# A change to a kernel

A Trainium2 kernel in raw Bass. Each change is traced through the code before it is run; then its result is given, and at the end why.

## The inputs

From the reference program:

~~~python
D_MODEL = 1024
BATCH = 1
SEQ = 512
DEPTH = 1
ATT_HEADS = 8
ATT_KV_HEADS = 2
ATT_HEAD_DIM = 128
ATT_GROUP = ATT_HEADS // ATT_KV_HEADS
ROPE_THETA = 500000.0
ROPE_FRACTION = 4
IDX_HEADS = 4
IDX_DIM = 64
TOPK_MAX = 256
Q_BLOCK = 128
SSM_EXPAND = 2
SSM_D_INNER = SSM_EXPAND * D_MODEL
SSM_HEAD_DIM = 64
SSM_HEADS = SSM_D_INNER // SSM_HEAD_DIM
SSM_GROUPS = 4
SSM_STATE = 128
SSM_CONV = 4
SSM_CHUNK = 128
N_BRANCHES = 2
EPS = 1e-6
ATT_Q_DIM = ATT_HEADS * ATT_HEAD_DIM
ATT_KV_DIM = ATT_KV_HEADS * ATT_HEAD_DIM
ATT_ROT_DIM = ATT_HEAD_DIM // ROPE_FRACTION
IDX_ROT_DIM = IDX_DIM // ROPE_FRACTION
SSM_CONV_DIM = SSM_D_INNER + 2 * SSM_GROUPS * SSM_STATE
IN_SPLITS = (ATT_Q_DIM, ATT_KV_DIM, ATT_KV_DIM, ATT_Q_DIM, IDX_HEADS * IDX_DIM, IDX_DIM, IDX_HEADS,
             SSM_D_INNER, SSM_CONV_DIM, SSM_HEADS, N_BRANCHES * D_MODEL)
IN_DIM = sum(IN_SPLITS)
CHUNK = 64
ATTN_HEAD_DIM = 64
ATTN_WIDTH = D_MODEL // 2
ATTN_HEADS = ATTN_WIDTH // ATTN_HEAD_DIM
def setup_inputs(seed=0):
    out = dict(first_inputs(seed))
    for name, value in second_inputs(seed + 1).items():
        if name != "x":
            out[name + "_2"] = value
    return out
def setup_inputs(seed=0):
    import zlib
    import numpy as np
    out = dict(_drawn_inputs(seed))
    spreads = {}
    factors = {'ada_b': 5.642,
     'q_norm_g': 8.0,
     'k_norm_g': 8.0,
     'idx_k_ln_g': 8.0,
     'idx_k_ln_b': 8.0,
     'conv_b': 8.0,
     'd_skip': 4.357,
     'ssm_norm_g': 2.681,
     'norm1_gain_2': 7.149,
     'attn_q_gain_2': 8.0,
     'attn_k_gain_2': 8.0,
     'attn_out_gain_2': 64.0,
     'dn_a_log_2': 3.39,
     'dn_out_gain_2': 22.613,
     'norm2_gain_2': 38.056,
     'peer_query_gain_2': 36.248,
     'attn_rel_bias_2': 4.335}
    for name, (base, spread) in spreads.items():
        noise = np.random.default_rng([zlib.crc32(name.encode()), seed]).standard_normal(out[name].shape)
        drawn = base * np.exp(spread * noise) if base else spread * noise
        out[name] = jnp.asarray(drawn.astype(out[name].dtype))
    for name, factor in factors.items():
        out[name] = (out[name] * factor).astype(out[name].dtype)
    return out
~~~

## The kernel

This version passes the check below. Parts that the changes do not touch are left out, as marked.

~~~python
import math
from contextlib import ExitStack
import concourse.bass as bass
from concourse import mybir
import numpy as np
F32 = mybir.dt.float32
I32 = mybir.dt.int32
U32 = mybir.dt.uint32
ALU = mybir.AluOpType
ACT = mybir.ActivationFunctionType
AX = mybir.AxisListType.X
P = 128
D = 1024
KD = D // P
T = 512
# ... lines 16 to 28 left out
BH, BD = 8, 64
DH, CH = 4, 64
RH, RK, NKEY = 8, 16, 128
# ... lines 32 to 36 left out
ROWS = [("q_norm_g", 128), ("k_norm_g", 128), ("idx_k_ln_g", 64), ("idx_k_ln_b", 64), ("d_skip", 32),
        ("attn_q_gain_2", 64), ("attn_k_gain_2", 64), ("gate2_b", 1024), ("rel_far", 8)]
# ... lines 39 to 42 left out
def offsets(table):
    at, out = 0, {}
    for name, n in table:
        out[name] = (at, n)
        at += n
    return out, at
# ... lines 49 to 67 left out
COL_AT, NCOL = offsets(COLS)
ROW_AT, NROW = offsets(ROWS)
CONST_AT, NCONST = offsets(CONSTS)
class Signal:
    def __init__(self, ctx, nc, name):
        self.sem = ctx.enter_context(nc.semaphore(name))
        self.n = 0
def post(eng, ins, sig):
    ins.then_inc(sig.sem, 1)
    sig.n += 1
    eng.wait_ge(sig.sem, sig.n)
class Kernel:
    depth = KD
    def __init__(self, nc, ctx, dram, out):
        self.nc, self.ctx, self.dram, self.out = nc, ctx, dram, out
        sb = self.keep
        self.consts = sb("consts", [P, NCONST])
        self.cols = sb("cols", [P, NCOL])
        self.rows = sb("rows", [P, NROW])
        self.xT = sb("xT", [P, KD, T])
        self.hT = sb("hT", [P, KD, T])
        self.mod1 = sb("mod1", [P, 24])
        self.mod2 = sb("mod2", [P, 48])
        self.gate2 = sb("gate2", [P, D])
        self.ring = [sb(f"ring{i}", [P, KD, 512]) for i in range(SLOTS)]
        self.bank = [ctx.enter_context(nc.psum_tensor(f"bank{i}", [P, 512], F32)) for i in range(8)]
        self.vstep = Signal(ctx, nc, "vector_step")
        self.astep = Signal(ctx, nc, "scalar_step")
        self.gstep = Signal(ctx, nc, "gpsimd_step")
        self.loaded = [ctx.enter_context(nc.semaphore(f"weights_loaded{i}")) for i in range(SLOTS)]
        self.used = Signal(ctx, nc, "weights_used")
        self.output_stored = ctx.enter_context(nc.semaphore("output_stored"))
        self.issued = 0
        self.chunks = self.weight_chunks()
        self.modulation = Modulation(self)
    def keep(self, name, shape, dt=F32):
        return self.ctx.enter_context(self.nc.sbuf_tensor(name, shape, dt))
    def const(self, name, n=None, p=P):
        at, w = CONST_AT[name]
        return self.consts[0:p, at:at + (n or w)]
    def col(self, name, i=0, n=1, p=P):
        at, _ = COL_AT[name]
        return self.cols[0:p, at + i:at + i + n]
    def row(self, name, p=P):
        at, w = ROW_AT[name]
        return self.rows[0:p, at:at + w]
    def weight_chunks(self):
        flat = self.dram["weights"]
        at, out = 0, []
        for name, c, k0, n in WEIGHT_CHUNKS:
            out.append((name, c, k0, flat[at:at + D * n].rearrange("(p k n) -> p k n", p=P, n=n), n))
            at += D * n
# ... lines 120 to 131 left out
class Modulation:
    def __init__(self, k):
        self.k = k
        self.silu_c = k.keep("silu_c", [P, 2, 8])
        self.gs = [find(k, "ada_w", 0, 3072), find(k, "w_ada_2", 0, 6144)]
        self.steps = [(which, i, g) for which in range(2) for i, g in enumerate(self.gs[which])]
        self.row_in = k.ctx.enter_context(k.nc.semaphore("mod_row_copied"))
        self.turned = k.ctx.enter_context(k.nc.semaphore("mod_row_turned"))
        self.columns_in = k.ctx.enter_context(k.nc.semaphore("mod_columns_copied"))
# ... lines 141 to 184 left out
def load_norm_stage(k):
    nc, d, m = k.nc, k.dram, k.modulation
    act_squares = (1, 3, 5, 7)
    with ExitStack() as ctx:
# ... lines 189 to 216 left out
        def _(act):
# ... lines 218 to 226 left out
            post(act, act.activation(rstd[:], k.bank[4][:], ACT.Sqrt, bias=k.const("eps"), scale=1.0 / D), rooted)
            m.on_scalar(act, steps[:needed])
            act.wait_ge(shifted, 1)
            for i in range(KD):
                act.wait_ge(scaled, i + 1)
                last = act.activation(k.hT[:, i, :], k.hT[:, i, :], ACT.Identity, bias=k.mod1[:, i:i + 1],
                                      scale=gs[:, i:i + 1])
# ... lines 234 to 257 left out
        def _(dve):
# ... lines 259 to 266 left out
            post(dve, dve.reciprocal(rstd[:], rstd[:]), k.vstep)
# ... lines 268 to 271 left out
            post(dve, dve.tensor_tensor(k.mod1[:, 0:ready], k.mod1[:, 0:ready], k.col("ada_b", 0, ready), ALU.add), k.vstep)
            post(dve, dve.tensor_scalar(gs[:], k.mod1[:, 8:8 + KD], 1.0, None, ALU.add), k.vstep)
            dve.tensor_tensor(gs[:], gs[:], k.col("norm_g", 0, KD), ALU.mult).then_inc(shifted, 1)
            dve.wait_ge(m.columns_in, len(steps))
            post(dve, dve.tensor_tensor(k.mod1[:, ready:], k.mod1[:, ready:], k.col("ada_b", ready, 24 - ready), ALU.add),
                 k.vstep)
def norm_stage(k, name, gain, mod, shift, scale):
    nc = k.nc
    act_squares, pool_scales = (1, 3, 5, 7), (2, 4, 7)
    with ExitStack() as ctx:
        sq = ctx.enter_context(nc.sbuf_tensor(f"{name}_squares", [P, KD, T], F32))
        rstd = ctx.enter_context(nc.sbuf_tensor(f"{name}_rstd", [P, T], F32))
        gs = ctx.enter_context(nc.sbuf_tensor(f"{name}_gain", [P, KD], F32))
# ... lines 285 to 293 left out
        def _(dve):
# ... lines 295 to 297 left out
            post(dve, dve.tensor_scalar(gs[:], mod[:, scale:scale + KD], 1.0, None, ALU.add), k.vstep)
            post(dve, dve.tensor_tensor(gs[:], gs[:], k.col(gain, 0, KD), ALU.mult), k.vstep)
# ... lines 300 to 319 left out
        def _(act):
# ... lines 321 to 323 left out
            post(act, act.activation(rstd[:], k.bank[0][:], ACT.Sqrt, bias=k.const("eps"), scale=1.0 / D), rooted)
            by_vector = 0
            for i in range(KD):
# ... lines 327 to 331 left out
                last = act.activation(k.hT[:, i, :], k.hT[:, i, :], ACT.Identity, bias=mod[:, shift + i:shift + i + 1],
                                      scale=gs[:, i:i + 1])
            post(act, last, k.astep)
class Projection:
    def __init__(self, k, ctx, name, plan, banks=range(8), ring=None, width=T):
        self.k, self.banks, self.plan, self.width = k, list(banks), plan, width
        self.ring = k if ring is None else ring
        self.done = ctx.enter_context(k.nc.semaphore(f"{name}_product"))
        self.freed = Signal(ctx, k.nc, f"{name}_freed")
        self.made = self.taken = self.n_blocks = 0
        self.there, self.ends = [], []
        count = 0
        for kind, gs, _, _ in plan:
            outs = self._outs(kind, gs)
            self.n_blocks += outs * len(gs)
            for i in range(outs):
                self.ends.append(self.n_blocks - outs + i)
                if i == outs - 1:
                    self.there.append((self.ring.used.sem, gs[-1] + 1))
                else:
                    count += 1
                    self.there.append((self.done, count))
# ... lines 354 to 357 left out
    def tick(self, out, span):
# ... lines 359 to 368 left out
    def blocks(self, pe, items=None):
        ring = self.ring
        for kind, gs, fixed, part in (self.plan if items is None else self.plan[items]):
            outs = self._outs(kind, gs)
            held = [None] * outs
            for which, g in enumerate(gs):
# ... lines 375 to 395 left out
        sem, value = self.there[self.taken]
# ... lines 397 to 403 left out
def find(k, name, c0, n, k0=0):
    return [g for g, (w, c, kk, _, _) in enumerate(k.chunks) if w == name and c0 <= c < c0 + n and kk == k0]
def attention_projection_stage(k, t):
    nc = k.nc
    with ExitStack() as ctx:
# ... lines 409 to 419 left out
        def _(act):
            for c, (dst, c0, n) in enumerate([(t.q, 0, 512), (t.q, 512, 512), (t.kv, 0, 512), (t.ix, 0, IDX_COLS)]):
# ... lines 422 to 429 left out
def rotate(k, dve, x, cos, sin, tmp, half, heads):
# ... lines 431 to 434 left out
    post(dve, dve.tensor_tensor(a, x1, c, ALU.mult), k.vstep)
    post(dve, dve.tensor_tensor(b, x2, s, ALU.mult), k.vstep)
    post(dve, dve.tensor_tensor(e, x2, c, ALU.mult), k.vstep)
    post(dve, dve.tensor_tensor(f, x1, s, ALU.mult), k.vstep)
    post(dve, dve.tensor_tensor(x1, a, b, ALU.subtract), k.vstep)
    post(dve, dve.tensor_tensor(x2, e, f, ALU.add), k.vstep)
def attention_rotary_stage(k, t):
    nc, d = k.nc, k.dram
    with ExitStack() as ctx:
# ... lines 444 to 478 left out
        def _(dve):
            def v(ins):
                post(dve, ins, k.vstep)
# ... lines 482 to 514 left out
            for x4, at, heads, gain in ((q4, 0, AH, "q_norm_g"), (k4, 32, AKV, "k_norm_g")):
                r = rstd[:, at:at + NT * heads].rearrange("p (t h) -> p t h", t=NT)
                v(dve.tensor_tensor(x4, x4, bc(r, 3, [P, NT, heads, P]), ALU.mult))
                g = k.row(gain).unsqueeze(1).unsqueeze(1).broadcast_to([P, NT, heads, P])
                v(dve.tensor_tensor(x4, x4, g, ALU.mult))
            v(dve.tensor_tensor(ki, ki, bc(rstd[:, 40:44], 2, [P, NT, 64]), ALU.mult))
            v(dve.tensor_tensor(ki, ki, bc(k.row("idx_k_ln_g"), 1, [P, NT, 64]), ALU.mult))
            v(dve.tensor_tensor(ki, ki, bc(k.row("idx_k_ln_b"), 1, [P, NT, 64]), ALU.add))
# ... lines 523 to 532 left out
        def _(act):
# ... lines 534 to 538 left out
            post(act, act.activation(rstd[:], ssum[:], ACT.Sqrt, bias=k.const("eps"), scale=1.0 / P), rooted)
            m.on_scalar(act, steps[2:])
            for n, dst in enumerate([t.qT[:, h, :] for h in range(AH)] + [t.kT[:, h, :] for h in range(AKV)]
# ... lines 542 to 547 left out
        def _(pe):
# ... lines 549 to 556 left out
            for n, src in enumerate(srcs):
# ... lines 558 to 562 left out
def selection_stage(k, t):
    nc = k.nc
    with ExitStack() as ctx:
# ... lines 566 to 588 left out
        def _(pe):
            for i in range(1, NT):
# ... lines 591 to 593 left out
                for h in range(IH):
                    p0 = 64 * (h % 2)
                    pe.matmul(k.bank[h][:, 0:w], t.qiT[p0:p0 + 64, h // 2, i * P:(i + 1) * P],
                              t.kiT[p0:p0 + 64, 0:w], start=True, stop=True).then_inc(logits, 1)
# ... lines 598 to 613 left out
        def _(dve):
            def v(ins):
                post(dve, ins, k.vstep)
# ... lines 617 to 619 left out
            for i in range(1, NT):
                w = (i + 1) * P
                for h in range(IH):
# ... lines 623 to 626 left out
                    else:
                        ins = dve.scalar_tensor_tensor(score[:, 0:w], relu[:, h, 0:w], wh, score[:, 0:w],
                                                       ALU.mult, ALU.add)
                        post(dve, ins, summed if h == IH - 1 else k.vstep)
# ... lines 631 to 648 left out
            at, _w = ROW_AT["gate2_b"]
            for half in range(2):
                v(dve.tensor_tensor(k.gate2[:, half * 512:(half + 1) * 512], k.bank[4 + 2 * half][:],
                                    k.rows[:, at + half * 512:at + (half + 1) * 512], ALU.add))
def attention_stage(k, t):
    nc = k.nc
    scale = float(P) ** -0.5
    with ExitStack() as ctx:
        def sb(name, shape):
            return ctx.enter_context(nc.sbuf_tensor(name, shape, F32))
        s_at, p_at = [0, P, 3 * P, 6 * P], [0, 4 * P, 7 * P, 9 * P]
        s = sb("scores", [P, 2, 10 * P])
# ... lines 661 to 663 left out
        scored = ctx.enter_context(nc.semaphore("scores_made"))
        read = Signal(ctx, nc, "scores_read")
# ... lines 666 to 668 left out
        flipped = ctx.enter_context(nc.semaphore("probs_flipped"))
# ... lines 670 to 675 left out
        def _(pe):
            def scores(h):
                for i in range(NT):
                    if h > 0:
                        pe.wait_ge(read.sem, NT * (h - 1) + i + 1)
                    w = (i + 1) * P
                    pe.matmul(k.bank[i][:, 0:w], t.qT[:, h, i * P:w], t.kT[:, h // 4, 0:w],
                              start=True, stop=True).then_inc(scored, 1)
            scores(0)
            scores(1)
            for h in range(AH):
                for i in range(NT):
# ... lines 688 to 690 left out
                    for j in range(i + 1):
                        b, c = place[j]
                        c += (i - j) * P
                        last = pe.transpose(k.bank[b][:, c:c + P], s[:, h % 2, s_at[i] + j * P:s_at[i] + (j + 1) * P], k.const("ident"))
                last.then_inc(flipped, 1)
                if h + 2 < AH:
                    scores(h + 2)
# ... lines 698 to 705 left out
        def _(dve):
            def softmax_in(h):
                for i in range(NT):
                    w = (i + 1) * P
                    dve.wait_ge(scored, NT * h + i + 1)
                    if h >= 2:
                        dve.wait_ge(flipped, h - 1)
                    post(dve, dve.scalar_tensor_tensor(s[:, h % 2, s_at[i]:s_at[i] + w], k.bank[i][:, 0:w], scale,
                                                       t.madd[:, i, 0:w], ALU.mult, ALU.add), read)
                    post(dve, dve.tensor_reduce(top[:, h % 2, i:i + 1], s[:, h % 2, s_at[i]:s_at[i] + w], AX, ALU.max, negate=True), topped)
            def softmax_out(h):
                dve.wait_ge(exped.sem, NT * (h + 1))
                post(dve, dve.reciprocal(den[:, h % 2, :], den[:, h % 2, :]), k.vstep)
                for i in range(NT):
                    w = (i + 1) * P
                    post(dve, dve.tensor_scalar(s[:, h % 2, s_at[i]:s_at[i] + w], s[:, h % 2, s_at[i]:s_at[i] + w], den[:, h % 2, i:i + 1],
# ... lines 722 to 725 left out
            softmax_in(0)
            softmax_in(1)
            for h in range(AH):
# ... lines 729 to 731 left out
                if h + 2 < AH:
                    softmax_in(h + 2)
            gate(AH - 1)
        @block.scalar
        def _(act):
            def exps(h):
                for i in range(NT):
# ... lines 739 to 742 left out
                    post(act, act.activation(s[:, h % 2, s_at[i]:s_at[i] + w], s[:, h % 2, s_at[i]:s_at[i] + w], ACT.Exp,
                                             bias=top[:, h % 2, i:i + 1], accum_out=den[:, h % 2, i:i + 1]), exped)
            exps(0)
            exps(1)
            for h in range(AH):
                act.wait_ge(flipped, h + 1)
# ... lines 749 to 800 left out
def ssm_projection_stage(k, t):
    nc = k.nc
    with ExitStack() as ctx:
# ... lines 804 to 828 left out
        def _(act):
# ... lines 830 to 836 left out
            for j in range(24):
                sem, value = pj.there[j + 1]
                act.wait_ge(sem, value)
                post(act, act.activation(t.xbcT[:, j, :], k.bank[(j + 1) % 8][:], ACT.Identity,
                                         bias=k.col("conv_b", j), scale=k.col("conv_w", 3 * 24 + j)), first_tap)
# ... lines 842 to 847 left out
        def _(dve):
            def v(ins):
                post(dve, ins, k.vstep)
# ... lines 851 to 870 left out
            for j in range(24):
                bank = pj.next(dve)
                dve.wait_ge(first_tap.sem, j + 1)
                for back in (1, 2, 3):
# ... lines 875 to 877 left out
                    post(dve, ins, convolved if back == 3 else k.vstep)
                dve.sem_inc(pj.freed.sem, 1)
                pj.freed.n += 1
def ssd_stage(k, t):
    nc = k.nc
    HG = SH // SG
    with ExitStack() as ctx:
# ... lines 885 to 936 left out
        def _(sp):
# ... lines 938 to 941 left out
            for n, (g, c) in enumerate(units):
# ... lines 943 to 1019 left out
        def _(act):
# ... lines 1021 to 1038 left out
            def root(n):
# ... lines 1040 to 1044 left out
                a(act.activation(mine, mine, ACT.Ln, bias=k.const("eps"), scale=1.0 / 512))
                post(act, act.activation(mine, mine, ACT.Exp, scale=-0.5), rooted)
            def store(n):
                g, c = units[n]
                act.wait_ge(back, n + 1)
                for j in range(4):
                    ins = act.activation(t.xbcT[:, 4 * g + j, c * P:(c + 1) * P], k.bank[7][:, j * P:(j + 1) * P],
                                         ACT.Copy, scale=k.col("ssm_norm_g", 4 * g + j))
# ... lines 1053 to 1075 left out
        def _(dve):
            def v(ins):
                post(dve, ins, k.vstep)
# ... lines 1079 to 1129 left out
        def _(pool):
            def p(ins):
                post(pool, ins, k.gstep)
            def front(n):
# ... lines 1134 to 1139 left out
                pool.tensor_tensor(skip[:], x3, bc(k.row("d_skip")[:, hs], 2, tall), ALU.mult)
# ... lines 1141 to 1208 left out
def second_projection_stage(k, t):
    nc, d = k.nc, k.dram
    with ExitStack() as ctx:
        xa, neg, e, u, ln = (cut(t.arena, 19968 + 512 * n, T, p=DH) for n in range(5))
        sq = cut(t.arena, 22528, NT * 512)
        rb, ssum = cut(t.arena, 24576, 384, p=BH), cut(t.arena, 24960, 2, NT * BH)
# ... lines 1215 to 1235 left out
        def _(sp):
# ... lines 1237 to 1242 left out
            near = bass.AP(tensor=rel.tensor, offset=0, ap=[[1, P], [384, BH], [1, 256]])
            sp.dma_start(t.near[:], near).then_inc(t.near_in, 16)
# ... lines 1245 to 1255 left out
        def _(act):
# ... lines 1257 to 1267 left out
            for dst in (t.qa, t.ka, t.va):
# ... lines 1269 to 1271 left out
                if dst is t.ka:
                    act.wait_ge(squares_summed.sem, 2)
                    post(act, act.activation(ssum[:], ssum[:], ACT.Sqrt, bias=k.const("eps"), scale=1.0 / BD), rooted)
            for j in range(12):
# ... lines 1276 to 1279 left out
                post(act, act.activation(tap[:, j % 2, :], raw[:, j % 2, :], ACT.Copy,
                                         scale=k.col("dn_conv_w_2", 3 * 12 + j)), tapped)
# ... lines 1282 to 1290 left out
        def _(dve):
            def v(ins):
                post(dve, ins, k.vstep)
            v(dve.memset(ones[:], 1.0))
            dve.wait_ge(bias_in, 16)
            post(dve, dve.tensor_copy(rb[:, 0:127], rb[:, 127:128].broadcast_to([BH, 127])), padded)
# ... lines 1297 to 1313 left out
            for w, x in enumerate((t.qa, t.ka)):
# ... lines 1315 to 1317 left out
                ins = dve.tensor_reduce(ssum[:, w, :], sq[:].rearrange("p (a d) -> p a d", d=BD), AX, ALU.add)
# ... lines 1319 to 1321 left out
            for w, (x, gain) in enumerate(((t.qa, "attn_q_gain_2"), (t.ka, "attn_k_gain_2"))):
                x3 = x[:].rearrange("p t (h d) -> p (t h) d", h=BH)
                v(dve.tensor_tensor(x3, x3, bc(ssum[:, w, :], 2, [P, NT * BH, BD]), ALU.mult))
                v(dve.tensor_tensor(x3, x3, bc(k.row(gain), 1, [P, NT * BH, BD]), ALU.mult))
            for j in range(12):
                dve.wait_ge(tapped.sem, j + 1)
                for b in (1, 2, 3):
# ... lines 1329 to 1331 left out
                    post(dve, ins, convolved if b == 3 else k.vstep)
def band_setup_stage(k, t):
    nc = k.nc
    with ExitStack() as ctx:
        turned = ctx.enter_context(nc.semaphore("band_turned"))
        turned_in = Signal(ctx, nc, "band_turned_in")
        flipped = ctx.enter_context(nc.semaphore("near_bias_flipped"))
# ... lines 1339 to 1341 left out
        def _(pe):
# ... lines 1343 to 1348 left out
            pe.wait_ge(turned_in.sem, 4)
            pe.wait_ge(t.near_in, 16)
            for j in range(4):
                last = pe.matmul(k.bank[j][:], k.const("flip"), t.near[:, 2 * j:2 * j + 2, :].rearrange("p h s -> p (h s)"),
                                 start=True, stop=True)
            last.then_inc(flipped, 1)
        @block.scalar
        def _(act):
            for n in range(8):
                dst = (t.qaT, t.kaT)[n // 4][:, n % 4, :]
                act.wait_ge(turned, n + 1)
                act.activation(dst, k.bank[n][:], ACT.Copy).then_inc(turned_in.sem, 1)
            turned_in.n += 8
            act.wait_ge(turned_in.sem, 8)
        @block.vector
        def _(dve):
            dve.wait_ge(flipped, 1)
            for j in range(4):
                mine = t.near[:, 2 * j:2 * j + 2, :]
                post(dve, dve.tensor_copy(mine, k.bank[j][:].rearrange("p (h s) -> p h s", h=2)), flipped_in)
# ... lines 1369 to 1376 stand in the diff
            for _ in stage.programs[name](eng):
                pass
    with k.nc.Block() as block:
        @block.sync
        def _(sp):
            run("sync", sp)
        @block.tensor
        def _(pe):
            run("tensor", pe)
        @block.scalar
        def _(act):
            run("scalar", act)
        @block.vector
        def _(dve):
            run("vector", dve)
def chain(stages, name, eng, left):
    base = 0
    for n, stage in enumerate(stages):
        yield base
        if n > 0:
# ... lines 1397 to 1405 stand in the diff
        self.at = next(program, None)
    def upto(self, tick):
        while self.at is not None and self.at <= tick:
            self.at = next(self.program, None)
class HalfRing:
    depth = KD // 2
    def __init__(self, k, ctx, wanted, slots):
        self.slots = slots
        self.chunks = []
        for g in wanted:
            name, c, k0, source, n = k.chunks[g]
            for low in (0, self.depth):
                self.chunks.append((name, c, k0, source[:, low:low + self.depth, :], n))
        self.loaded = [ctx.enter_context(k.nc.semaphore(f"late_weights_loaded{i}")) for i in range(len(slots))]
        self.used = Signal(ctx, k.nc, "late_weights_used")
        self.issued = 0
    def stream(self, sp, last):
        for g in range(self.issued, min(len(self.chunks), last + 1)):
            n = len(self.slots)
            if g >= n:
# ... lines 1426 to 1433 left out
HT = NT // 2
class Half:
    def __init__(self, k, t, h):
        self.h = h
        self.tiles = (HT * h, HT * h + 1)
        self.tok = slice(H2 * h, H2 * (h + 1))
        self.bank = k.bank if h == 0 else k.bank[2:]
        a = t.arena
        def view(at, *dims, p=P):
            return cut(a, at, *dims, p=p)
        if h == 0:
# ... lines 1445 to 1459 left out
            self.scores = [view(14848, 2048), view(16896, 2048)]
        else:
# ... lines 1462 to 1477 left out
            self.scores = [view(7168, 2048), view(14848, 2048)]
        self.gcB = view(own, DH, H2)
        self.ob = view(own, HT, 512)
        self.at = view(own + 1024, HT, DH, P)
# ... lines 1482 to 1485 left out
        self.spare = [view(at, DH, P) for at in spare]
        self.near, self.va, self.state = view(0, BH, 256), view(2048, NT, 512), view(10240, DH, P)
        self.betaT, self.gcT = view(9216, T, p=DH)[:, self.tok], view(9728, T, p=DH)[:, self.tok]
def cut(ap, at, *dims, p=P):
    size = math.prod(dims)
    flat = ap[0:p, at:at + size]
    if len(dims) == 1:
        return flat
    if len(dims) == 2:
        return flat.rearrange("p (a b) -> p a b", a=dims[0])
    return flat.rearrange("p (a b c) -> p a b c", a=dims[0], b=dims[1])
def band_stage(k, t, hf, ctx):
    nc, bank, tiles = k.nc, hf.bank, hf.tiles
    tag = "ab"[hf.h]
    scale = float(BD) ** -0.5
    ws = [(i + 1) * P for i in tiles]
    s_at = [0, ws[0]]
    p_at, end = [], 0
    for j in range(tiles[-1] + 1):
        p_at.append(end)
        end += (tiles[-1] - max(j, tiles[0]) + 1) * P
    pieces = [(c, min(512, end - c)) for c in range(0, end, 512)]
    top, den = t.band_top, t.band_den
# ... lines 1509 to 1514 stand in the diff
    valued = ctx.enter_context(nc.semaphore(f"band_values_mixed_{tag}"))
    normed = Signal(ctx, nc, f"band_outputs_normed_{tag}")
    def place(i, j):
        return p_at[j] + (i - max(j, tiles[0])) * P
    def tensor(pe):
        def scores(h):
            p0 = BD * (h % 2)
# ... lines 1522 to 1527 stand in the diff
            for a, i in enumerate(tiles):
                pe.wait_ge(exped.sem, HT * h + a + 1)
                if h > 0 and a == 0:
                    pe.wait_ge(copied.sem, len(pieces) * h)
                for j in range(i + 1):
                    c = place(i, j)
                    last = pe.transpose(bank[2 + c // 512][:, c % 512:c % 512 + P],
                                        hf.s[:, h % 2, s_at[a] + j * P:s_at[a] + (j + 1) * P], k.const("ident"))
            last.then_inc(flipped, 1)
        def values(h):
            if h > 0:
                pe.wait_ge(normed.sem, h)
            pe.wait_ge(copied.sem, len(pieces) * (h + 1))
            for a, i in enumerate(tiles):
                for j in range(i + 1):
                    c = place(i, j)
                    last = pe.matmul(bank[4][:, a * BD:(a + 1) * BD], hf.pT[:, h % 2, c:c + P],
                                     hf.va[:, j, h * BD:(h + 1) * BD], start=(j == 0), stop=(j == i))
            last.then_inc(valued, 1)
        for h in range(BH + 2):
# ... lines 1548 to 1570 stand in the diff
            dve.wait_ge(valued, h + 1)
            post(dve, dve.reciprocal(den[:, h % 2, :], den[:, h % 2, :]), k.vstep)
            o3 = bank[4][:, 0:HT * BD].rearrange("p (t d) -> p t d", t=HT)
            post(dve, dve.tensor_tensor(hf.oa[:, :, h * BD:(h + 1) * BD], o3, bc(den[:, h % 2, :], 2, [P, HT, BD]),
                                        ALU.mult), normed)
# ... lines 1576 to 1588 stand in the diff
                act.wait_ge(normed.sem, h - 1)
            mine = hf.s[:, h % 2, s_at[a]:s_at[a] + ws[a]]
            post(act, act.activation(mine, mine, ACT.Exp, bias=top[:, h % 2, a:a + 1],
                                     accum_out=den[:, h % 2, a:a + 1]), exped)
        def copies(h):
            act.wait_ge(flipped, h + 1)
            if h >= 2:
                act.wait_ge(valued, h - 1)
# ... lines 1597 to 1611 stand in the diff
    spread = ctx.enter_context(nc.semaphore(f"dn_exponents_spread_{tag}"))
    spread_in = Signal(ctx, nc, f"dn_exponents_in_{tag}")
    squared = Signal(ctx, nc, f"dn_squared_{tag}")
    summed = ctx.enter_context(nc.semaphore(f"dn_squares_summed_{tag}"))
    rooted = Signal(ctx, nc, f"dn_roots_{tag}")
    inverted = Signal(ctx, nc, f"dn_inverse_roots_{tag}")
    roots_out = ctx.enter_context(nc.semaphore(f"dn_roots_spread_{tag}"))
    v_turned = ctx.enter_context(nc.semaphore(f"dn_v_turned_{tag}"))
    v_in = Signal(ctx, nc, f"dn_v_rows_in_{tag}")
    scaled = Signal(ctx, nc, f"dn_columns_scaled_{tag}")
    k_turned = ctx.enter_context(nc.semaphore(f"dn_k_turned_{tag}"))
    expo = Signal(ctx, nc, f"dn_row_exponents_{tag}")
    expd = Signal(ctx, nc, f"dn_row_exps_{tag}")
    shape = [P, HT, DH, P]
    def heads(x):
        return x.rearrange("p t (h d) -> p t h d", h=DH)
    def pair(g):
        return dT[:, 2 * g:2 * g + 2, :].rearrange("p a t -> p (a t)")
    def tensor(pe):
        yield 0
        for h in range(DH):
# ... lines 1633 to 1656 left out
        for g, b in enumerate((3, 4, 0, 1)):
# ... lines 1658 to 1673 left out
    def scalar(act):
# ... lines 1675 to 1691 left out
        post(act, act.activation(hf.rr, bank[5][0:2 * DH, 0:H2], ACT.Sqrt, bias=k.const("eps", p=2 * DH)), rooted)
# ... lines 1693 to 1697 left out
    def vector(dve):
        def v(ins):
            post(dve, ins, k.vstep)
# ... lines 1701 to 1704 left out
        for odd in range(2):
# ... lines 1706 to 1708 left out
            post(dve, ins, expo if odd else k.vstep)
# ... lines 1710 to 1720 left out
        for g, b in enumerate((3, 4, 0, 1)):
# ... lines 1722 to 1729 left out
        for g, b in enumerate((2, 5)):
# ... lines 1731 to 1739 left out
    return Stage(12, tensor=tensor, vector=vector, scalar=scalar)
def delta_solve_stage(k, t, hf, ctx):
# ... lines 1742 to 1747 left out
    class Lane:
        def __init__(self, a):
            def sem(name):
                return ctx.enter_context(nc.semaphore(f"{name}{a}_{tag}"))
            def sig(name):
                return Signal(ctx, nc, f"{name}{a}_{tag}")
            self.a = a
            self.dec, self.low, self.lowT, self.x, self.xT = hf.spare[5 * a:5 * a + 5]
            self.part, self.yy = self.dec, self.low
            self.products, self.flipped, self.solved = sem("dn_products"), sem("dn_lower_flipped"), sem("dn_solved")
            self.first, self.second = sem("dn_level_first"), sem("dn_level_second")
            self.diff, self.exped, self.lowered = sig("dn_decay_exponents"), sig("dn_decays"), sig("dn_lower_ready")
            self.begun, self.first_in = sig("dn_level_ready"), sig("dn_level_first_in")
            self.inverted, self.solved_in = sig("dn_inverted"), sig("dn_solved_in")
            self.bank = [hf.bank[b][:].rearrange("p (h l) -> p h l", h=DH) for b in hf.lane_banks[a]]
            self.ts = slice(a * P, (a + 1) * P)
            self.along = hf.gcB[:, :, self.ts]
            self.mine = bc(t.gc_row[:, a, :], 2, full)
    lanes = [Lane(0), Lane(1)]
    LEVEL0, EACH = 7, 4
    SOLVED = LEVEL0 + EACH * n_lvl
    def steps():
        for c in range(SOLVED + 4):
            for lane in lanes:
                yield c, lane, lanes[1 - lane.a], c - 2 * lane.a
    def tensor(pe):
        for c, lane, other, r in steps():
# ... lines 1775 to 1783 left out
            elif r == 3:
# ... lines 1785 to 1789 left out
                last.then_inc(lane.flipped, 1)
# ... lines 1791 to 1804 left out
            elif r == SOLVED:
# ... lines 1806 to 1818 left out
    def scalar(act):
        for c, lane, _, r in steps():
# ... lines 1821 to 1829 left out
            elif r == SOLVED + 1:
# ... lines 1831 to 1834 left out
    def vector(dve):
        def v(ins):
            post(dve, ins, k.vstep)
        for c, lane, _, r in steps():
# ... lines 1839 to 1849 left out
            elif r == 3:
                v(dve.tensor_tensor(lane.dec, lane.along, lane.mine, ALU.subtract))
                post(dve, dve.tensor_tensor(lane.dec, lane.dec, bc(k.const("upper_add"), 1, full), ALU.min), lane.diff)
            elif r == 4:
                v(dve.scalar_tensor_tensor(lane.x, lane.low, -1.0, bc(k.const("lvl1"), 1, full), ALU.mult, ALU.mult))
                v(dve.tensor_tensor(lane.x, lane.x, bc(k.const("ident"), 1, full), ALU.add))
                dve.wait_ge(lane.flipped, 1)
                v(dve.tensor_copy(lane.lowT, lane.bank[2]))
            elif r == 5:
                dve.wait_ge(lane.exped.sem, 2)
                v(dve.tensor_tensor(hf.at[:, lane.a], lane.bank[1], lane.dec, ALU.mult))
                v(dve.scalar_tensor_tensor(lane.xT, lane.lowT, -1.0, bc(k.const("lvl1T"), 1, full), ALU.mult, ALU.mult))
            elif r == 6:
                v(dve.tensor_tensor(lane.xT, lane.xT, bc(k.const("ident"), 1, full), ALU.add))
                post(dve, dve.tensor_tensor(lane.part, lane.lowT, bc(k.const(levels[0]), 1, full), ALU.mult), lane.begun)
            elif 0 <= m < n_lvl and part == 3:
                dve.wait_ge(lane.second, m + 1)
                last_level = m == n_lvl - 1
                dve.tensor_tensor(lane.x, lane.x, lane.bank[0], ALU.subtract)
                post(dve, dve.tensor_tensor(lane.xT, lane.xT, lane.bank[1], ALU.subtract),
                     lane.inverted if last_level else k.vstep)
# ... lines 1871 to 1877 stand in the diff
    state, vnew = hf.state, hf.vnew
    kept = Signal(ctx, nc, f"dn_state_ready_{tag}")
    removed = ctx.enter_context(nc.semaphore(f"dn_state_weighted_{tag}"))
    state_read = ctx.enter_context(nc.semaphore(f"dn_query_products_{tag}"))
    v_ok = Signal(ctx, nc, f"dn_v_new_ready_{tag}")
    added = ctx.enter_context(nc.semaphore(f"dn_chunk_products_{tag}"))
    mixed = ctx.enter_context(nc.semaphore(f"dn_outputs_mixed_{tag}"))
    stored = Signal(ctx, nc, f"dn_chunk_stored_{tag}")
    chunks = range(H2 // CH)
    def b3(i):
        return hf.bank[i][:].rearrange("p (h l) -> p h l", h=DH)
    def rows(n):
        return n // 2, slice(CH * (n % 2), CH * (n % 2 + 1))
    def tensor(pe):
        for n in chunks:
            a, ps = rows(n)
            cs = slice(n * CH, (n + 1) * CH)
            yield 3 * n
            if n > 0 or hf.h == 0:
                pe.wait_ge(kept.sem, n + 1 - hf.h)
            for h in range(DH):
# ... lines 1899 to 1910 left out
            for h in range(DH):
                last = pe.matmul(b3(1)[ps, h], hf.at[ps, a, h, ps], vnew[ps, h], start=False, stop=(h == DH - 1))
            last.then_inc(mixed, 1)
    def vector(dve):
# ... lines 1915 to 1917 left out
        for n in chunks:
# ... lines 1919 to 1925 left out
            post(dve, dve.tensor_tensor(state, state, bc(t.egl[:, :, n], 2, [P, DH, P]), ALU.mult), k.vstep)
# ... lines 1927 to 1935 left out
    return Stage(13, tensor=tensor, vector=vector, scalar=scalar)
def second_out_stage(k, t, hf, ctx, ring, plan, load):
    nc, bank = k.nc, hf.bank
# ... lines 1939 to 1954 left out
    def vector(dve):
        def v(ins):
            post(dve, ins, k.vstep)
# ... lines 1958 to 1963 left out
        for a in range(HT):
            for h in range(DH):
                at = HT + a * DH + h
                ins = dve.scalar_tensor_tensor(ob4[:, a, h], ob4[:, a, h], ss[:, at:at + 1], zb4[:, a, h], ALU.mult, ALU.mult)
        post(dve, ins, ready)
        for n in range(8):
            yield 7 + pj.tick(n, 16)
# ... lines 1971 to 1974 left out
    def scalar(act):
        yield 0
        for a in range(HT):
            ins = act.activation(hf.junk[:, a, :], hf.oa[:, a, :], ACT.Square,
                                 scale=0.5, accum_out=ss[:, a:a + 1])
# ... lines 1980 to 1982 left out
        post(act, act.activation(ss[:], ss[:], ACT.Sqrt, bias=k.const("eps"), scale=1.0 / P), rooted)
        yield 2
        act.wait_ge(inverted.sem, 1)
        for a in range(HT):
            ins = act.activation(hf.oa[:, a, :], hf.oa[:, a, :], ACT.Copy, scale=ss[:, a:a + 1])
        post(act, ins, band_ready)
        for n, j in enumerate((0, 1, 2, 3, 4, 5, 6, 7)):
# ... lines 1990 to 1993 left out
            post(act, act.activation(hf.mixT[:, j, :], bank[n // 2][:, (n % 2) * H2:(n % 2 + 1) * H2], ACT.Copy, scale=gain),
                 copied)
    def tensor(pe):
        for n, j in enumerate((0, 1, 2, 3, 4, 5, 6, 7)):
# ... lines 1998 to 2007 left out
        for n, _ in enumerate(pj.blocks(pe)):
            yield 6 + n * 16 // pj.n_blocks
    return Stage(25, tensor=tensor, vector=vector, scalar=scalar, sync=sync)
def norm3_stage(k, t, hf, ctx):
    nc, bank = k.nc, hf.bank
# ... lines 2013 to 2020 left out
    def vector(dve):
        yield 0
        post(dve, dve.tensor_scalar(gs[:], k.mod2[:, 32:32 + KD], 1.0, None, ALU.add), k.vstep)
        post(dve, dve.tensor_tensor(gs[:], gs[:], k.col("norm2_gain_2", 0, KD), ALU.mult), k.vstep)
# ... lines 2025 to 2030 left out
        post(dve, dve.reciprocal(rstd[:], rstd[:]), k.vstep)
# ... lines 2032 to 2046 left out
    def scalar(act):
# ... lines 2048 to 2053 left out
        post(act, act.activation(rstd[:], bank[0][:, 0:H2], ACT.Sqrt, bias=k.const("eps"), scale=1.0 / D), rooted)
        for j in range(KD):
            yield 6 + j // 2
            act.wait_ge(scaled.sem, j // 2 + 1)
            last = act.activation(hf.mixT[:, j, :], hf.mixT[:, j, :], ACT.Identity, bias=k.mod2[:, 24 + j:25 + j],
                                  scale=gs[:, j:j + 1])
        post(act, last, k.astep)
    return Stage(11, tensor=tensor, vector=vector, scalar=scalar)
def rows_stage(k, t, hf, ctx):
    nc, bank = k.nc, hf.bank
# ... lines 2064 to 2068 left out
    def tensor(pe):
        for n, (src, _, a, side) in enumerate(jobs):
# ... lines 2071 to 2077 left out
    def scalar(act):
        for n, (_, dst, a, side) in list(enumerate(jobs))[0::2]:
# ... lines 2080 to 2082 left out
    def vector(dve):
        for n, (_, dst, a, side) in list(enumerate(jobs))[1::2]:
# ... lines 2085 to 2093 left out
    return Stage(6, tensor=tensor, vector=vector, scalar=scalar, sync=sync)
def query_stage(k, t, hf, ctx, ring, plan, load):
    nc, d, bank = k.nc, k.dram, hf.bank
# ... lines 2097 to 2104 left out
    scored = ctx.enter_context(nc.semaphore(f"key_scores_made_{tag}"))
# ... lines 2106 to 2116 left out
    def tensor(pe):
# ... lines 2118 to 2125 left out
        for n, _ in enumerate(pj.blocks(pe)):
# ... lines 2127 to 2142 left out
        for n in range(4 * HT):
# ... lines 2144 to 2152 left out
            last.then_inc(scored, 1)
    def scalar(act):
        for b in range(2 * RH):
            yield pj.tick(b, 32) + 1
            out = pj.next(act)
            post(act, act.activation(hf.queries[b], out[:, 0:H2], ACT.Copy), pj.freed)
        if hf.h == 0:
            act.wait_ge(keys_turned, 1)
            for w in range(2):
                post(act, act.activation(keyT[:, w, :], bank[5][:, w * P:(w + 1) * P], ACT.Copy,
                                         scale=k.col("peer_query_gain_2", w)), keys_ok)
        yield 34
        act.wait_ge(summed, RH)
        post(act, act.activation(mine, bank[4][:, 0:HT * RH], ACT.Sqrt, bias=k.const("eps"), scale=1.0 / (2 * P)), rooted)
        for n in range(4 * HT):
            a, quarter = n // 4, n % 4
            yield 35 + n
            act.wait_ge(scored, n + 1)
            if hf.h == 1 and a == 1 and quarter == 0:
                act.wait_ge(t.routed.sem, RH)
            post(act, act.activation(hf.scores[a][:, quarter * 512:(quarter + 1) * 512], bank[n % 4][:], ACT.Copy), scores_in)
    def vector(dve):
        for b in range(2 * RH):
            h, half = b // 2, b % 2
            yield pj.tick(b, 32) + 2
# ... lines 2178 to 2183 left out
        post(dve, dve.reciprocal(mine, mine), k.vstep)
        yield 44
        dve.wait_ge(scores_in.sem, 4 * HT)
    return Stage(45, tensor=tensor, vector=vector, scalar=scalar, sync=sync)
def expert_stage(k, t, halves, late):
# ... lines 2189 to 2191 left out
    with ExitStack() as ctx:
# ... lines 2193 to 2221 left out
        def scores(i):
            return halves[i // HT].scores[i % HT]
# ... lines 2224 to 2231 left out
        place = {job: n for n, job in enumerate(order)}
        @block.gpsimd
        def _(pool):
            for n, (kind, u, s) in enumerate(order):
# ... lines 2236 to 2251 left out
        def _(dve):
            other = Woven(chain(late, "vector", dve, left_stage))
            def v(ins):
                post(dve, ins, k.vstep)
# ... lines 2256 to 2266 left out
            def route(u):
                i, h = units[u]
                for w in range(2):
                    b = 2 * h + w
                    yield from top16(vals[:, w, :], kidx[:, w, :], scores(i)[:, b * NKEY:(b + 1) * NKEY], NKEY)
# ... lines 2272 to 2277 left out
                for w, (op, by) in enumerate(((ALU.logical_shift_right, 4), (ALU.bitwise_and, 15))):
# ... lines 2279 to 2292 left out
                at = i * RH + h
                post(dve, dve.tensor_scalar(gates[:, i, mine], ctop[:], ctop[:, 0:1], t.q_rstd[:, at:at + 1],
                                            ALU.subtract, ALU.mult), soft_in)
            def dot(u, s):
                i, _ = units[u]
                row = arrived(dve, ("down", u, s))
                if u >= 2 and s == 0:
                    dve.wait_ge(weighed.sem, u - 1)
                post(dve, dve.tensor_tensor_reduce(row, row, h_row(i), 1.0, 0.0, ALU.mult, ALU.add,
# ... lines 2302 to 2341 left out
        def _(act):
# ... lines 2343 to 2350 left out
            for u in range(N):
# ... lines 2352 to 2356 left out
                for s in range(RK):
# ... lines 2358 to 2360 left out
                    act.activation(diag[n % DR], k.const("ident"), ACT.Copy,
                                   scale=coef[:, u % 2, s:s + 1]).then_inc(diag_ok.sem, 1)
# ... lines 2363 to 2368 left out
        def _(pe):
            other = Woven(chain(late, "tensor", pe, left_stage))
            for u, (i, h) in enumerate(units):
                for s in range(RK):
# ... lines 2373 to 2375 left out
                    row = arrived(pe, ("up", u, s))
                    n = u * RK + s
                    pe.wait_ge(diag_ok.sem, n + 1)
                    for half in range(2):
                        last = pe.matmul(k.bank[half][:], diag[n % DR], row[:, half * 512:(half + 1) * 512],
# ... lines 2381 to 2394 left out
def second_block(k):
    nc = k.nc
    with ExitStack() as ctx:
# ... lines 2398 to 2400 left out
        t.rel_scratch = nc.dram_tensor("rel_bias_scratch", (BH, 384), F32, kind="Internal").ap()
# ... lines 2402 to 2422 left out
        t.qaT, t.kaT = k.hT[:, 0:4, :], k.hT[:, 4:8, :]
# ... lines 2424 to 2426 left out
        with ExitStack() as now:
            t.near, t.near_in = first.near, now.enter_context(nc.semaphore("near_bias_in"))
# ... lines 2429 to 2446 left out
        slots = [cut(t.arena, at, HalfRing.depth, 512) for at in (4096, 0, 2048)]
# ... lines 2448 to 2480 left out
def _tables():
    p = np.arange(P)
    row, colm = p[:, None], p[None, :]
    same64 = (row // 64) == (colm // 64)
    m = {"ident": np.eye(P), "flip": np.eye(P)[::-1], "strip_heads": (np.arange(P) % 32 == 0), "ones": np.ones((P, P)), "causal_add": np.where(colm <= row, 0.0, NEG),
         "s_le_l": (row <= colm), "strict_add": np.where(same64 & (colm < row), 0.0, NEG), "upper_add": np.where(same64 & (row <= colm), 0.0, NEG),
         "pick8": np.broadcast_to(np.arange(15)[None, :] == 7, (P, 15)),
         "iota16": np.tile(np.arange(16), (P, 1)), "eps": np.full((P, 1), EPS),
         "band_add": np.where((colm // 64) <= (row // 64), 0.0, NEG)}
# ... lines 2490 to 2493 left out
    for size in (1, 2, 4, 8, 16, 32):
        low = ((row // (2 * size)) == (colm // (2 * size))) & (row % (2 * size) >= size) & (colm % (2 * size) < size)
# ... lines 2496 to 2502 left out
def _layout(inputs):
# ... lines 2504 to 2528 left out
    rows["rel_far"] = a["attn_rel_bias_2"][0][:, 256]
    out["rows"] = np.ascontiguousarray(np.concatenate([rows[n] for n, _ in ROWS])[None, :])
    return out
def kernel(**inputs):
# ... lines 2533 to 2536 left out
    dram = {n: nc.dram_tensor(f"in_{n}", a.shape, mybir.dt.from_np(a.dtype), kind="ExternalInput").ap()
# ... lines 2538 to 2542 left out
~~~

## The check

Each version is built for the chip and then run in the instruction-level simulator with its race detector on. The run must end, and the outputs must be finite and agree with the reference within bounds. A version can fail by a data race, a semaphore race, a deadlock, NaN or inf, wrong values, a read of memory that it has not written, or a refusal by the build. The simulator fills memory that was never written with NaN and refuses most reads of bytes that still belong to an earlier tile.

## Change 1, to the kernel above

~~~diff
--- before.py
+++ after.py
@@ -1369,8 +1369,10 @@
             diag = t.near[:, :, P:2 * P]
             post(dve, dve.tensor_tensor(diag, diag, bc(k.const("band_add"), 1, [P, BH, P]), ALU.add), k.vstep)
 class Stage:
-    def __init__(self, ticks, **programs):
-        self.ticks, self.programs = ticks, programs
+    def __init__(self, ticks, pace=3, **programs):
+        self.ticks, self.pace, self.programs = ticks, pace, programs
+    def at(self, tick):
+        return tick * self.pace // 3
 def alone(k, stage):
     def run(name, eng):
         if name in stage.programs:
@@ -1397,9 +1399,9 @@
             eng.wait_ge(left, 4 * n)
         if name in stage.programs:
             for tick in stage.programs[name](eng):
-                yield base + tick
+                yield base + stage.at(tick)
         eng.sem_inc(left, 1)
-        base += stage.ticks
+        base += stage.at(stage.ticks)
 class Woven:
     def __init__(self, program):
         self.program = program
@@ -1509,6 +1511,7 @@
     scored = ctx.enter_context(nc.semaphore(f"band_scores_made_{tag}"))
     read = Signal(ctx, nc, f"band_scores_read_{tag}")
     topped = Signal(ctx, nc, f"band_tops_{tag}")
+    far_in = Signal(ctx, nc, f"band_far_scores_in_{tag}")
     exped = Signal(ctx, nc, f"band_exps_{tag}")
     flipped = ctx.enter_context(nc.semaphore(f"band_probs_flipped_{tag}"))
     copied = Signal(ctx, nc, f"band_probsT_copied_{tag}")
@@ -1522,6 +1525,8 @@
             for a, i in enumerate(tiles):
                 if h > 0:
                     pe.wait_ge(read.sem, HT * (h - 1) + a + 1)
+                    if i >= 2:
+                        pe.wait_ge(far_in.sem, HT * (h - 1) + a + 1)
                 pe.matmul(bank[a][:, 0:ws[a]], t.qaT[p0:p0 + BD, h // 2, i * P:(i + 1) * P],
                           t.kaT[p0:p0 + BD, h // 2, 0:ws[a]], start=True, stop=True).then_inc(scored, 1)
         def flips(h):
@@ -1548,23 +1553,25 @@
             yield 3 * h
             if h < BH:
                 scores(h)
+            yield 3 * h + 1
             if h >= 2:
                 values(h - 2)
-            yield 3 * h + 1
+            yield 3 * h + 2
             if 1 <= h <= BH:
                 flips(h - 1)
     def vector(dve):
-        def softmax_in(h, a):
-            i, w, at = tiles[a], ws[a], s_at[a]
+        def near(h, a):
+            w, at = ws[a], s_at[a]
             dve.wait_ge(scored, HT * h + a + 1)
             if h >= 2:
                 dve.wait_ge(flipped, h - 1)
-            if i >= 2:
-                post(dve, dve.tensor_scalar(hf.s[:, h % 2, at:at + w - 2 * P], bank[a][:, 0:w - 2 * P], scale,
-                                            k.row("rel_far")[:, h:h + 1], ALU.mult, ALU.add), k.vstep)
             nw = min(w, 2 * P)
             post(dve, dve.scalar_tensor_tensor(hf.s[:, h % 2, at + w - nw:at + w], bank[a][:, w - nw:w], scale,
                                                hf.near[:, h, 2 * P - nw:2 * P], ALU.mult, ALU.add), read)
+        def tops(h, a):
+            w, at = ws[a], s_at[a]
+            if tiles[a] >= 2:
+                dve.wait_ge(far_in.sem, HT * h + a + 1)
             post(dve, dve.tensor_reduce(top[:, h % 2, a:a + 1], hf.s[:, h % 2, at:at + w], AX, ALU.max,
                                         negate=True), topped)
         def out(h):
@@ -1576,13 +1583,25 @@
         for h in range(BH + 2):
             yield 3 * h + 1
             if h < BH:
-                softmax_in(h, 0)
+                near(h, 0)
+            yield 3 * h + 2
+            if h < BH:
+                tops(h, 0)
+                near(h, 1)
             if h >= 2:
                 out(h - 2)
-            yield 3 * h + 2
+            yield 3 * h + 3
             if h < BH:
-                softmax_in(h, 1)
+                tops(h, 1)
     def scalar(act):
+        def far(h, a):
+            if tiles[a] >= 2:
+                act.wait_ge(scored, HT * h + a + 1)
+                if h >= 2:
+                    act.wait_ge(flipped, h - 1)
+                w = ws[a] - 2 * P
+                post(act, act.activation(hf.s[:, h % 2, s_at[a]:s_at[a] + w], bank[a][:, 0:w], ACT.Identity, scale=scale,
+                                         bias=k.row("rel_far")[:, h:h + 1]), far_in)
         def exps(h, a):
             act.wait_ge(topped.sem, HT * h + a + 1)
             if h >= 2 and a == 0:
@@ -1597,15 +1616,19 @@
             for c, w in pieces:
                 post(act, act.activation(hf.pT[:, h % 2, c:c + w], bank[2 + c // 512][:, 0:w], ACT.Copy), copied)
         for h in range(BH + 2):
-            yield 3 * h + 2
+            yield 3 * h + 1
+            if h < BH:
+                for a in range(HT):
+                    far(h, a)
+            yield 3 * h + 3
             if h < BH:
                 exps(h, 0)
             if 1 <= h <= BH:
                 copies(h - 1)
-            yield 3 * h + 3
+            yield 3 * h + 4
             if h < BH:
                 exps(h, 1)
-    return Stage(3 * BH + 8, tensor=tensor, vector=vector, scalar=scalar)
+    return Stage(3 * BH + 8, pace=4, tensor=tensor, vector=vector, scalar=scalar)
 def delta_setup_stage(k, t, hf, ctx):
     nc, bank, dT = k.nc, hf.bank, hf.dT
     tag = "ab"[hf.h]
@@ -1871,7 +1894,7 @@
                 if not last_level:
                     mask = bc(k.const(levels[m + 1]), 1, full)
                     post(dve, dve.tensor_tensor(lane.part, lane.lowT, mask, ALU.mult), lane.begun)
-    return Stage(SOLVED + 5, tensor=tensor, vector=vector, scalar=scalar)
+    return Stage(SOLVED + 5, pace=4, tensor=tensor, vector=vector, scalar=scalar)
 def delta_scan_stage(k, t, hf, ctx):
     nc = k.nc
     tag = "ab"[hf.h]
~~~

### Trace

1. The diff, hunk by hunk.
 - `Stage` gains `pace=3` and `at(tick)`, which returns `tick * self.pace // 3`.
 - `chain` yields `base + stage.at(tick)` and advances by `stage.at(stage.ticks)`.
 - `band_stage` gains the Signal `far_in`.
 - `scores(h)` on TensorE also waits on `far_in` where `i >= 2`.
 - TensorE's yields move: values to 3h+1, flips to 3h+2.
 - VectorE's `softmax_in` becomes `near` and `tops`. The far `tensor_scalar` is removed, and the yields become 3h+1, 3h+2, 3h+3.
 - ScalarE gains `far(h, a)`, reading `bank[a][:, 0:w]` and writing the far columns of `hf.s`. Its yields become 3h+1, 3h+3, 3h+4.
 - The band and delta solve stages take `pace=4`.

2. Does the rescaled tick keep its order? With pace 3, `tick * 3 // 3` is the old tick. With pace 4, ticks 0,1,2,3,4 become 0,1,2,4,5, strictly increasing. The band stage's last yield is ScalarE's at h=9: 27+4=31, below 3*8+8=32, and `at` maps these to 41 and 42. No yield passes the stage's end. `Woven` has an attribute also called `at`, but it is another class. `Stage(..., pace=4, tensor=...)` binds by keyword, so `programs` does not receive pace.

3. Do the band programs wait for each other in a cycle? For half 1, `tiles` is (2, 3) and HT is 2.
 - h=0: TensorE issues `scores(0)` at 0. ScalarE's `far(0,0)` and `far(0,1)` wait for `scored` 1 and 2 and raise `far_in` to 1 and 2. VectorE does `near(0,0)` on scored 1, `tops(0,0)` on far_in 1, `near(0,1)` and `tops(0,1)` on far_in 2. Then `exps(0,0)` and `exps(0,1)` follow on topped 1 and 2.
 - h=1: `scores(1)` waits for read 1 and far_in 1, then 2 and 2. All were posted without needing scores(1).
 - h=4: `near` and `far` wait for flipped 3, made by `flips(2)` at tensor tick 11, before 13. `flips(2)` waits for exped 5 and 6, from ScalarE ticks 9 and 10. `values(2)` at 13 waits for copied 3*len(pieces), from `copies(2)` at ScalarE tick 12. `out(2)` at 14 waits for valued 3. `exps(4,0)` at 15 waits for normed 3, which that `out(2)` posts.
 - h=9: `values(7)` at 28, `out(7)` at 29. Copies end at h=8 with `copies(7)`.
 The loops drain, so no deadlock inside the band stage.

4. Counts of `far_in`. `post` increments by 1 and only ScalarE posts. The far calls run h=0..7 with a=0,1, so the value after (h,a) is 2h+a+1, which is what `HT * h + a + 1` asks for. For half 0, tiles are (0, 1): `tiles[a] >= 2` and `i >= 2` are both false, so nothing waits on the semaphore. One engine raises it, monotonically.

5. Are the bytes of `hf.s` ordered? For tile 2, ws[0]=384, so far writes columns 0:128 and near 128:384. For tile 3, ws[1]=512, at 384: far covers 256 columns and near the last 256. They are disjoint. `tops` reads both after its own `read` post and after far_in. `exps` reads them after topped. Reuse of the `h % 2` half is behind `dve.wait_ge(flipped, h - 1)` and the same wait in `far`. For `top`, that flipped value implies exps(h-2) ended. No byte race turns up here.

6. Operands of the new activation: input in PSUM, fp32; output in SBUF; scale an immediate; bias a [P, 1] slice of `k.row("rel_far")`, loaded long before and read by the removed instruction too. `Identity` with a pointer bias occurs elsewhere. scale*x+bias equals the old mult then add apart from rounding. Values hold.

7. Is the PSUM bank used by one engine at a time? Previously VectorE read `bank[a][:, 0:w-2P]` and then `bank[a][:, w-nw:w]`, in one stream. Now for half 1, h=0, a=0 the lines are `act.wait_ge(scored, 1)` followed by ScalarE reading bank[0] columns 0:128, and `dve.wait_ge(scored, 1)` followed by VectorE reading bank[0] columns 128:384. `hf.bank` is `k.bank[2:]`, so this is physical bank 2, all 128 partitions on both sides. Does a line order the two? `near` has no wait on far_in; only `tops`, after it, does. `far` has no wait on `read`; only TensorE does. The `flipped` waits are common to both engines and order neither against the other.

8. Does disjointness of columns, or both being reads, close it? The Trainium skill's page on PSUM says no: two engines on one bank and one 32-partition quadrant collide, ScalarE reads with VectorE reads included, disjoint columns included. The hardware does not arbitrate, raises an error, and colliding readers mostly get wrong data. Both accesses span all four quadrants.

9. Could timing keep them apart? Both engines are released by the same increment. In half 1 a=1, w=512: ScalarE reads 256 columns of physical bank 3 on scored 2, while VectorE reaches `near(0,1)` after `tops(0,0)`. That wait on far_in 1 orders near(0,1) only after far(0,0), not after far(0,1). It repeats on every h from 0 to 7. Half 0 is free of it.

10. PE overwriting the bank: `scores(h+1)` waits for both read and far_in, so writes against reads are closed.

11. The longer chain: band grows 32 to 42, and the solve stage grows by a third. The expert stage's `upto` calls and the sizing of its ticks are left out, so whether the late chain still ends in time cannot be settled from the print.

12. Weighing: semaphore counts, byte order in `hf.s` and the band stage's waits hold. The one exposed place is `bank[a]` in half 1, read by ScalarE and VectorE with no ordering, a PSUM bank conflict under the rule in step 8. What remains uncertain is whether the detector counts read against read. The forecast is a data race of the bank-conflict kind, met first at h=0, a=0 of half 1; a pass follows if only conflicts with a write are counted.

Verdict before the run: it fails with a data race (chance of passing: 46 in 100).

### Result

The version failed with a data race.

~~~text
PsumBankConflict: PSUM bank conflict (core 0): DVE READ(bank2) and the earlier Activation READ(bank2) both use PSUM bank 2, partitions 0-31, and nothing orders them: the earlier instruction is Activation instruction #638 and engine DVE is only synchronized with Activation instructions through #635.
Prior Instruction I-16605 : ACT Activation wait:S[band_scores_made_b]>=1 out=[dt.float32@second_arena_set+20992:[[25200, 128], [1, 128]]] in=[dt.float32@bank2_set:[[512, 128], [1, 128]], dt.float32@rows_set+1568:[[1576, 128], [1, 1]], 0.125, 0] func=ActivationFunctionType.Identity  update:S[band_far_scores_in_b]++1
Current Instruction I-12496 : DVE TensorScalarPtr wait:S[band_scores_made_b]>=1 out=[dt.float32@second_arena_set+21120:[[25200, 128], [1, 256]]] in=[dt.float32@bank2_set+128:[[512, 128], [1, 256]], 0.125, dt.float32@second_arena_set:[[25200, 128], [1, 256]]] op0=AluOpType.mult reverse0=False op1=AluOpType.add reverse1=False apply_transpose=False is_tensor_scalar_addr=False is_scalar_tensor_tensor=True is_tensor_tensor_scan=False negate_second_output=False  update:S[band_scores_read_b]++1
~~~

## Trying a fix

Steps 7 and 9 found it: ScalarE's `far` (instruction #638) and VectorE's `near` both start on `band_scores_made_b` >= 1 and read bank 2. `near` needs the `far_in` wait itself, and gets a tick after `far`'s 3h+1, so that no wait pairs equal ticks.

~~~diff
--- before.py
+++ after.py
@@ -1564,4 +1564,6 @@
             w, at = ws[a], s_at[a]
             dve.wait_ge(scored, HT * h + a + 1)
+            if tiles[a] >= 2:
+                dve.wait_ge(far_in.sem, HT * h + a + 1)
             if h >= 2:
                 dve.wait_ge(flipped, h - 1)
@@ -1582,9 +1584,7 @@
                                         ALU.mult), normed)
         for h in range(BH + 2):
-            yield 3 * h + 1
+            yield 3 * h + 2
             if h < BH:
                 near(h, 0)
-            yield 3 * h + 2
-            if h < BH:
                 tops(h, 0)
                 near(h, 1)
~~~

`far_in` at 2h+a+1 means ScalarE's read of `bank[a]` is complete before VectorE's begins, for both tiles and every h. The next `far` follows `scores(h+1)`, which waits for `read`. The move keeps producers earlier: `far` at 3h+1, `near` at 3h+2, `scores(h+1)` at 3h+3. `far` never waits for this head's `near`, so no cycle arises. What remains is the left-out weaving under the longer pace, a modest risk. Chance of passing: 86 in 100.

The patched version passed the check.

The run confirms that `far_in`, waited for in `near` before its bank read, cures the fault for both tiles of half 1. The patched version was not run on a chip. It gives up the overlap of `far` and `near` on one tile and keeps the new split. The later tick for `near(h, 0)` was not tested alone, and whether it is needed rests on left-out weaving lines. The `far_in` waits in `tops` and `scores` are now redundant.

## Why change 1 failed

The rule comes from the Trainium skill's page on PSUM: two engines on one bank and one 32-partition quadrant collide, two reads at disjoint columns included. Before the change both bank reads stood in VectorE's one stream, so no second engine read the bank. A chip would be harmed where the reads overlap (not run): that page measures an error raised and mostly wrong data for colliding reads.

The trace in hindsight. Steps 7 and 8 decided it, and both hold: step 7 finds no wait between the two reads, and step 8 refuses both excuses, disjoint columns and read against read. The result settles the doubt in step 12, "whether the detector counts read against read": it does. One clause of step 3 is false: `near(0,1)` does not wait for `far_in` 2 in that version. It waits for `scored` 2 and stands behind `tops(0,0)`, as step 9 has it. Step 11 rests on left-out lines, the `upto` calls; the patched version keeps both `pace=4` settings and passed, so the longer chain did not fail the check. The bank 3 pair of step 9 is likely a second instance, which the message does not name; the same wait in `near` orders it.

To carry over. When part of a PSUM tile's evacuation moves to another engine and both engines still read one bank and quadrant, check that a wait stands before the second engine's bank read and not merely before the use of the results; disjoint columns and two reads do not excuse it.
